# A change to a kernel

A Trainium2 kernel in Tile for eight cores. Each change is traced through the code before it is run; then its result is given, and at the end why.

## The inputs

From the reference program:

~~~python
D_MODEL = 2048
BATCH = 1
SEQ = 512
DEPTH = 2
N_MIXERS = 2
GRID_W = 64
N_META = 16
NORM_EPS = 1e-6
ATTN_HEADS = 16
ATTN_KV_HEADS = 8
ATTN_GROUP = ATTN_HEADS // ATTN_KV_HEADS
ATTN_HEAD_DIM = 128
ATTN_WIDTH = ATTN_HEADS * ATTN_HEAD_DIM
ATTN_KV_WIDTH = ATTN_KV_HEADS * ATTN_HEAD_DIM
ATTN_IN = 2 * ATTN_WIDTH + 2 * ATTN_KV_WIDTH
Q_BLOCK = 128
ROPE_THETA = 10000.0
ROPE_AXIS_DIM = ATTN_HEAD_DIM // 2
GLA_HEADS = 4
GLA_KEY_DIM = D_MODEL // 2
GLA_VALUE_DIM = D_MODEL
GLA_HEAD_K = GLA_KEY_DIM // GLA_HEADS
GLA_HEAD_V = GLA_VALUE_DIM // GLA_HEADS
GLA_GATE_RANK = 16
GLA_GATE_NORMALIZER = 16.0
GLA_CHUNK = 64
GLA_IN = 2 * GLA_KEY_DIM + 2 * GLA_VALUE_DIM + 2 * GLA_GATE_RANK
N_ATTN_LAYERS = (DEPTH + 1) // 2
N_GLA_LAYERS = DEPTH // 2
kernel_name = "hybrid_attn_gla_interleaved_encoder"
_drawn_inputs = setup_float32
def setup_float32(seed: int = 0) -> dict:
    key = jax.random.key(0)
    ks = jax.random.split(key, 13)
    f32 = jnp.float32
    nrm = lambda k, shape, scale: jax.random.normal(k, shape, f32) * scale
    return {
        "x": nrm(ks[0], (BATCH, SEQ, D_MODEL), 1.0),
        "meta_tokens": nrm(ks[1], (N_META, D_MODEL), 1.0),
        "pre_norm": 1.0 + nrm(ks[2], (DEPTH, D_MODEL), 0.02),
        "post_norm": 1.0 + nrm(ks[3], (DEPTH, D_MODEL), 0.02),
        "attn_w_in": nrm(ks[4], (N_ATTN_LAYERS, D_MODEL, ATTN_IN), D_MODEL ** -0.5),
        "attn_q_norm": 1.0 + nrm(ks[5], (N_ATTN_LAYERS, ATTN_HEAD_DIM), 0.02),
        "attn_k_norm": 1.0 + nrm(ks[6], (N_ATTN_LAYERS, ATTN_HEAD_DIM), 0.02),
        "attn_w_out": nrm(ks[7], (N_ATTN_LAYERS, ATTN_WIDTH, D_MODEL), ATTN_WIDTH ** -0.5),
        "gla_w_in": nrm(ks[8], (N_GLA_LAYERS, D_MODEL, GLA_IN), D_MODEL ** -0.5),
        "gla_gk_up": nrm(ks[9], (N_GLA_LAYERS, 2, GLA_GATE_RANK, GLA_KEY_DIM), GLA_GATE_RANK ** -0.5),
        "gla_gk_bias": nrm(ks[10], (N_GLA_LAYERS, 2, GLA_KEY_DIM), 0.1),
        "gla_o_norm": 1.0 + nrm(ks[11], (N_GLA_LAYERS, GLA_HEAD_V), 0.02),
        "gla_w_out": nrm(ks[12], (N_GLA_LAYERS, GLA_VALUE_DIM, D_MODEL), GLA_VALUE_DIM ** -0.5),
    }
def setup_float32(seed=0):
    import zlib
    import numpy as np
    out = dict(_drawn_inputs(seed))
    spreads = {}
    factors = {'attn_k_norm': 2.782, 'gla_o_norm': 4.811}
    for name, (base, spread) in spreads.items():
        noise = np.random.default_rng([zlib.crc32(name.encode()), seed]).standard_normal(out[name].shape)
        drawn = base * np.exp(spread * noise) if base else spread * noise
        out[name] = __import__('jax').numpy.asarray(drawn.astype(out[name].dtype))
    for name, factor in factors.items():
        out[name] = (out[name] * factor).astype(out[name].dtype)
    return out
def setup_inputs():
    return {k: jnp.asarray(v).astype(jnp.bfloat16) for k, v in setup_float32(0).items()}
~~~

## The kernel

This version passes the check below. Parts that the changes do not touch are left out, as marked.

~~~python
import numpy as np
import ml_dtypes
import concourse.bass as bass
from concourse import mybir
from concourse.replica_groups import get_cc_xor_peer_info
BF = mybir.dt.bfloat16
F = mybir.dt.float32
AF = mybir.ActivationFunctionType
OP = mybir.AluOpType
AX = mybir.AxisListType
GROUPS = [list(range(8))]
L = 528
EPS = 1e-6
LO = (0, 272)
WID = (272, 256)
TILES = (((16, 128, 0), (144, 128, 1), (0, 16, 4)), ((0, 128, 2), (128, 128, 3)))
OFF = (16, 144, 272, 400, 0)
def input_shard_spec():
    sh = ("core_a", "core_b", "hbm")
    return {
        "attn_w_out": (None, None, sh),
        "gla_w_out": (None, None, sh),
        "post_norm": (None, sh),
    }
def _constants():
# ... lines 26 to 44 left out
    col = np.tile(np.arange(64), 8).astype(np.float32)
# ... lines 46 to 52 left out
def kernel(tc, ins, outs):
# ... lines 54 to 62 left out
    with ExitStack() as es:
        P = es.enter_context(tc.sbuf_pool(name="persist", bufs=1))
        PS = es.enter_context(tc.psum_pool(name="psum", bufs=1))
        def big():
            return PS.tile([128, 2, 512], F, tag="big", bufs=2, name="big")
        def acc():
            return PS.tile([128, 512], F, tag="acc", bufs=2, name="acc")
        def bank(dtype=F):
            n = 512 if dtype == F else 1024
            return PS.tile([128, n], dtype, tag="bank", bufs=2, name="bank")
        def v2(ap):
            return ap.rearrange("p (a f) -> p a f", a=2)
        def half(t):
            return t[:, :, 0:264]
        pid = nc.sync.partition_id()
        hd = pid // 2
        rowsc = P.tile([42, 128], BF, name="rowsc")
        nc.scalar.dma_start(out=rowsc[0:32, :], in_=ins["pre_norm"].rearrange("a (k p) -> (a k) p", p=128))
        cfirst = P.tile([128, 384], BF, name="cfirst")
# ... lines 82 to 86 left out
        xt = P.tile([128, 4, 2048], BF, name="xt", tag="xt")
        xm = P.tile([16, 2048], BF, name="xm", tag="xm")
        W0 = P.tile([128, 16, 384], BF, name="W0", tag="W")
        W0b = P.tile([128, 16, 384], BF, name="W0b", tag="Wk")
# ... lines 91 to 93 left out
        crest = P.tile([128, 2208], BF, name="crest")
# ... lines 95 to 112 left out
        xo = P.tile([128, 4, 256], BF, name="xo")
        xom = P.tile([16, 256], BF, name="xom")
        nc.sync.dma_start(out=xo[:], in_=x_v[:, :, bass.ds(pid * 256, 256)])
        nc.sync.dma_start(out=xom[:], in_=meta_d[:, bass.ds(pid * 256, 256)])
        WO0 = P.tile([128, 16, 256], BF, name="WO0", tag="WO")
        nc.sync.dma_start(out=WO0[:], in_=wo0_d.rearrange("(k p) n -> p k n", p=128))
        w1_v = w1_d.rearrange("(k p) n -> p k n", p=128)
        WV = P.tile([128, 16, 288], BF, name="WV", tag="WV")
        nc.sync.dma_start(out=WV[:, :, 0:256], in_=w1_v[:, :, bass.ds(pid * 256 + 2048, 256)])
        nc.sync.dma_start(out=WV[:, :, 256:288], in_=w1_v[:, :, 6144:6176])
        U = P.tile([33, 512], BF, name="U")
# ... lines 124 to 127 left out
        wpb = P.tile([128, 256], BF, name="wpb")
        nc.sync.dma_start(out=wpb[:], in_=ins["post_norm"][1:2, :].to_broadcast([128, 256]))
        WQ = P.tile([128, 16, 512], BF, name="WQ", tag="xt")
# ... lines 131 to 133 left out
        WO1t = P.tile([128, 6144], BF, name="WO1", tag="W")
        WO1 = WO1t[:, 0:4096].rearrange("p (k n) -> p k n", k=16)
        GR = WO1t[:, 4096:6144].bitcast(F).rearrange("p (x j f) -> p x j f", x=2, j=2)
# ... lines 137 to 139 left out
        LNEXP = "natural_log_exp_and_others"
        nc.scalar.preload_act_table_set(LNEXP)
        epsc = P.tile([128, 1], F, name="epsc")
        nc.gpsimd.memset(epsc[:], EPS)
        cols = P.tile([128, 42], F, name="cols")
# ... lines 145 to 147 left out
        YG = [P.tile([128, 2, 8, WID[x]], BF, name=f"YG{x}", tag=f"YG{x}") for x in range(2)]
        nt = (3, 2)
        SSG = [P.tile([128, 8, nt[x]], F, name=f"SSG{x}") for x in range(2)]
        S1G = [P.tile([128, 8, nt[x]], F, name=f"S1G{x}") for x in range(2)]
        esA = ExitStack()
        A = esA.enter_context(tc.sbuf_pool(name="attn", bufs=1))
        h0 = P.tile([128, 16, L], BF, name="h0", tag="h")
        hs = P.tile([128, 16, L], BF, name="hs", tag="hs")
        ssx = A.tile([128, 5, 4], F, name="ssx")
# ... lines 157 to 159 left out
        junk = A.tile([128, 512], BF, name="junk")
# ... lines 161 to 181 left out
        cq = A.tile([128, L], BF, name="cq")
        ck = A.tile([128, L], BF, name="ck")
        nc.gpsimd.tensor_scalar(out=ck[:], in0=cosT, scalar1=cols[:, 33:34], scalar2=None, op0=OP.mult)
        nc.gpsimd.tensor_scalar(out=cq[:], in0=cosT, scalar1=cols[:, 32:33], scalar2=None, op0=OP.mult)
        swq = A.tile([128, 128], BF, name="swq")
        swk = A.tile([128, 128], BF, name="swk")
        nc.vector.tensor_scalar(out=swk[:], in0=swap, scalar1=cols[:, 33:34], scalar2=None, op0=OP.mult)
        nc.vector.tensor_scalar(out=swq[:], in0=swap, scalar1=cols[:, 32:33], scalar2=None, op0=OP.mult)
        vx = A.tile([128, 5], F, name="vx")
        nc.vector.tensor_reduce(out=vx[:], in_=ssx[:], axis=AX.X, op=OP.add)
        nc.vector.tensor_scalar(out=vx[:], in0=vx[:], scalar1=1.0 / 2048, scalar2=EPS, op0=OP.mult, op1=OP.add)
        lx = A.tile([128, 5], F, name="lx")
        nc.scalar.activation(out=lx[:], in_=vx[:], func=AF.Ln)
        rx = A.tile([128, 5], F, name="rx")
        nc.scalar.activation(out=rx[:], in_=lx[:], func=AF.Exp, scale=-0.5)
        rx2 = A.tile([128, 5], F, name="rx2")
        nc.vector.tensor_scalar(out=rx2[:], in0=rx[:], scalar1=0.5, scalar2=None, op0=OP.mult)
        rxb = A.tile([128, 5], BF, name="rxb")
        nc.vector.tensor_copy(out=rxb[:], in_=rx[:])
        ev = A.tile([128, 5], BF, name="ev")
        nc.vector.tensor_scalar(out=ev[:], in0=vx[:], scalar1=128.0 * EPS, scalar2=None, op0=OP.mult)
        def bcast_rows(dst, colsb, accumulate=False):
            for t, lo, hi, a in ((4, 0, 16, 0), (0, 0, 128, 0), (1, 0, 120, 0), (1, 120, 128, 1), (2, 0, 128, 1), (3, 0, 128, 1)):
                base = OFF[t] - a * 264
                n = 16 if t == 4 else 128
                first = t == 4 or lo == 120
                nc.tensor.matmul(dst[:, a, base + lo:base + hi], colsb[0:n, t:t + 1].to_broadcast([n, 128]), ident[0:n, lo:hi],
                                 start=first or not accumulate, stop=not accumulate, skip_group_check=accumulate)
        TA = esA.enter_context(tc.sbuf_pool(name="attn_temps", bufs=2))
        def rope_in(ps, i):
            raw = A.tile([128, L], BF, name=f"raw{i}")
            sq = A.tile([128, L], BF, name=f"sq{i}")
            for a in range(2):
                c = slice(a * 264, (a + 1) * 264)
                nc.scalar.activation(out=raw[:, c], in_=ps[a][:, 0:264], func=AF.Copy)
                nc.vector.tensor_tensor(out=sq[:, c], in0=raw[:, c], in1=raw[:, c], op=OP.mult)
            return raw, sq
        def rope(raw, sq, ctab, sw, dst):
            ms = big()
            bcast_rows(ms, ev, accumulate=True)
            for a in range(2):
                nc.tensor.matmul(ms[:, a, 0:264], ones, sq[:, a * 264:(a + 1) * 264], start=False, stop=True, skip_group_check=True)
            lg = TA.tile([128, L], F, name="lg")
            nc.scalar.activation(out=v2(lg[:]), in_=half(ms), func=AF.Ln, scale=1.0 / 128)
            nc.scalar.activation(out=lg[:], in_=lg[:], func=AF.Exp, scale=-0.5)
            sp = big()
            for a in range(2):
                nc.tensor.matmul(sp[:, a, 0:264], sw[:], raw[:, a * 264:(a + 1) * 264], start=True, stop=True)
            t1 = TA.tile([128, L], F, name="t1")
            nc.gpsimd.tensor_tensor(out=t1[:], in0=raw[:], in1=ctab[:], op=OP.mult)
            t2 = TA.tile([128, L], F, name="t2")
# ... lines 233 to 235 left out
        kT = A.tile([128, L], BF, name="kT")
        q0T = A.tile([128, L], BF, name="q0T")
        q1T = A.tile([128, L], BF, name="q1T")
# ... lines 239 to 244 left out
        def proj(col0, x):
            ps = acc()
            for k in range(16):
                nc.tensor.matmul(ps[:, 0:WID[x]], W0b[:, k, col0:col0 + 128], h0[:, k, LO[x]:LO[x] + WID[x]], start=(k == 0), stop=(k == 15))
            return ps[:, 0:WID[x]]
        vT = A.tile([128, L], BF, name="vT")
# ... lines 251 to 256 left out
        V0 = A.tile([128, 5, 128], BF, name="V0")
# ... lines 258 to 262 left out
        rxB = A.tile([128, L], F, name="rxB")
        nc.scalar.activation(out=v2(rxB[:]), in_=half(prb), func=AF.Copy)
        sg = [[A.tile([128, WID[x]], BF, name=f"sg{x}{h}") for h in range(2)] for x in range(2)]
        def gates(x):
            w, cs = WID[x], slice(LO[x], LO[x] + WID[x])
            for h in range(2):
                gr = TA.tile([128, 272], F, name="gr")
                th = TA.tile([128, 272], BF, name="th")
                nc.vector.tensor_tensor(out=gr[:, 0:w], in0=proj(128 + h * 128, x), in1=rxB[:, cs], op=OP.mult)
                tanh = nc.scalar.activation(out=th[:, 0:w], in_=gr[:, 0:w], func=AF.Tanh, scale=0.5)
                nc.vector.scalar_tensor_tensor(out=sg[x][h][:], in0=th[:, 0:w], scalar=1.0, in1=gr[:, 0:w], op0=OP.add, op1=OP.mult)
            return tanh
        SC = 128.0 ** -0.5
        PT = [A.tile([128, 5, L], BF, name=f"PT{h}") for h in range(2)]
        qT = (q0T, q1T)
        def rowmax(lhsT, n, dst):
            sc = big()
            for a in range(2):
                nc.tensor.matmul(sc[0:n, a, 0:264], lhsT, kT[:, a * 264:(a + 1) * 264], start=True, stop=True)
            nc.vector.tensor_reduce(out=dst, in_=sc[0:n, :, 0:264], axis=AX.XY, op=OP.max)
        ug = [A.tile([128, 2 * WID[x]], BF, name=f"ug{x}") for x in range(2)]
        def weights(x):
            w, cs = WID[x], slice(LO[x], LO[x] + WID[x])
            for h in range(2):
                md = A.tile([128, w], BF, name=f"md{x}{h}")
                if x == 0:
                    nc.gpsimd.memset(md[:, 0:16], 0.0)
                for i, (lo, n, t) in enumerate(TILES[x]):
                    mx = TA.tile([128, 1], F, name="mx", bufs=4)
                    rowmax(qT[h][:, OFF[t]:OFF[t] + n], n, mx[0:n, :])
                    nc.vector.tensor_scalar(out=md[0:n, lo:lo + n], in0=nident[0:n, 0:n], scalar1=mx[0:n, :], scalar2=None, op0=OP.mult)
                for sts in ((0, 1), (2, 3), (4,)):
                    p = big()
                    ns = 16 if sts[0] == 4 else 128
                    for a, st in enumerate(sts):
                        nc.tensor.matmul(p[0:ns, a, 0:w], kT[:, OFF[st]:OFF[st] + ns], qT[h][:, cs], start=True, stop=False)
                        nc.tensor.matmul(p[0:ns, a, 0:w], ones[:, 0:ns], md[:], start=False, stop=True)
                    nc.scalar.activation(out=PT[h][0:ns, sts[0]:sts[-1] + 1, cs], in_=p[0:ns, 0:len(sts), 0:w], func=AF.Exp, scale=SC)
        def pv_part(x):
            w, cs = WID[x], slice(LO[x], LO[x] + WID[x])
            for h in range(2):
# ... lines 304 to 308 left out
                rs = A.tile([128, nt[x]], F, name=f"rs{x}{h}")
# ... lines 310 to 313 left out
                hi = A.tile([128, nt[x]], BF, name=f"hi{x}{h}")
                nc.vector.tensor_copy(out=hi[:], in_=rs[:])
                lw = A.tile([128, nt[x]], BF, name=f"lw{x}{h}")
# ... lines 317 to 321 left out
                gs = TA.tile([128, 272], F, name="gs")
# ... lines 323 to 328 left out
        def colsum(dst, sq, x):
            for i, (lo, n, t) in enumerate(TILES[x]):
                for j in range(2):
                    nc.tensor.matmul(dst[0:n, i:i + 1], sq[:, j, lo:lo + n], ones[:, 0:1], start=(j == 0), stop=(j == 1))
        def stat_cols(sq, x, name):
            pool_ = P
            ssb = bank()
            colsum(ssb, sq, x)
            ss = pool_.tile([128, nt[x]], F, name=f"{name}{x}")
            if x == 0:
                nc.vector.memset(ss[:], 0.0)
                nc.vector.tensor_copy(out=ss[0:16, 2:3], in_=ssb[0:16, 2:3])
            nc.vector.tensor_copy(out=ss[:, 0:2], in_=ssb[:, 0:2])
            return ss
        def rstd_cols(src, dst, dim, name):
            l = P.tile(list(dst.shape), F, name="rl" + name)
            nc.scalar.activation(out=l[:], in_=src[:], func=AF.Ln, scale=1.0 / dim, bias=epsc[:])
            return nc.scalar.activation(out=dst[:], in_=l[:], func=AF.Exp, scale=-0.5)
        ahead = {}
        def gathered_rstd(G, x, name):
            tot = P.tile([128, nt[x]], F, name=f"tot{name}{x}")
            red = nc.vector.tensor_reduce(out=tot[:], in_=G[:].rearrange("p r t -> p t r"), axis=AX.X, op=OP.add)
            r = P.tile([128, nt[x]], F, name=f"r{name}{x}")
            rstd = rstd_cols(tot, r, 2048, f"{name}{x}")
            rb = P.tile([128, nt[x]], BF, name=f"rb{name}{x}")
# ... lines 354 to 357 left out
            rB = P.tile([128, WID[x]], BF, name=f"rB{name}{x}")
# ... lines 359 to 362 left out
        OG = [A.tile([128, 8, 2 * WID[x]], BF, name=f"OG{x}") for x in range(2)]
        yw = [P.tile([128, 2, WID[x]], BF, name=f"yw{x}") for x in range(2)]
        xoT = P.tile([128, 2, L], BF, name="xoT", tag="xoT")
        wps = P.tile([128, 2], F, name="wps")
        ys = [P.tile([128, 2 * WID[x]], BF, name=f"ys{x}") for x in range(2)]
        sqy = [P.tile([128, 2, WID[x]], BF, name=f"sqy{x}") for x in range(2)]
        def wout0_mm(x, j):
            w, py = WID[x], acc()
            for r in range(8):
                for h in range(2):
                    nc.tensor.matmul(py[:, 0:w], WO0[:, 2 * r + h, j * 128:(j + 1) * 128], OG[x][:, r, h * w:(h + 1) * w],
                                     start=(r == 0 and h == 0), stop=(r == 7 and h == 1))
            return py
        def wout0_out(x, j, py):
            w = WID[x]
            nc.vector.tensor_scalar(out=ys[x][:, j * w:(j + 1) * w], in0=py[:, 0:w], scalar1=wps[:, j:j + 1], scalar2=None, op0=OP.mult)
            nc.scalar.activation(out=sqy[x][:, j, :], in_=py[:, 0:w], func=AF.Square)
        def wout0_res(x, py):
            for j in range(2):
                nc.scalar.activation(out=yw[x][:, j, :], in_=py[j][:, 0:WID[x]], func=AF.Copy, scale=cols[:, 34 + j:35 + j])
        AG = "R p f -> S p R f"
        shared = [t[:] for t in (*OG, *SSG)] + [YG[x][:, j] for x in range(2) for j in range(2)]
# ... lines 385 to 401 left out
            def send_y(x, j):
                w = WID[x]
                cc.remote_dma_broadcast_einops(YG[x][:, j], ys[x][:, j * w:(j + 1) * w], remote_sem=sem[f"y{x}{j}"], repeat=AG)
            def send_s(x):
                ss = stat_cols(sqy[x], x, "ss")
                cc.remote_dma_broadcast_einops(SSG[x][:], ss[:], remote_sem=sem[f"s{x}"], repeat=AG)
# ... lines 408 to 433 left out
        KQ = [P.tile([128, 8, WID[x] + 256], BF, name=f"KQ{x}", tag=("Wk", "WO")[x]) for x in range(2)]
        with tc.collective(replica_groups=GROUPS, shared_outs=[t[:] for t in (*KQ, *S1G)], sems=4) as cc:
            sem = dict(zip(("t0", "t1", "k0", "k1"), cc.sems))
            esA.close()
            B = es.enter_context(tc.sbuf_pool(name="gla", bufs=1, reuse_waits="tile"))
            h1o = [B.tile([128, 2, WID[x]], BF, name=f"h1o{x}") for x in range(2)]
            sq1 = [B.tile([128, 2, WID[x]], BF, name=f"sq1{x}") for x in range(2)]
            V1 = B.tile([128, 5, 256], BF, name="V1")
            lrs = B.tile([128, 5, 32], BF, name="lrs")
            lrr = B.tile([128, 5, 32], F, name="lrr")
            r1B2 = [B.tile([128, WID[x]], F, name=f"r1B2{x}") for x in range(2)]
            lrT = B.tile([33, L], BF, name="lrT")
            g = B.tile([128, 5, 512], BF, name="g")
            T = es.enter_context(tc.sbuf_pool(name="temps", bufs=2, reuse_waits="tile"))
            h1 = P.tile([128, 16, L], BF, name="h1", tag="h")
            sgw = [B.tile([128, 2, 256], BF, name=f"sgw{x}") for x in range(2)]
            wo2 = B.tile([128, 4], F, name="wo2")
            nc.vector.tensor_scalar(out=wo2[:], in0=cols[:, 38:42], scalar1=0.5, scalar2=None, op0=OP.mult)
            nc.gpsimd.memset(lrT[32:33, :], 1.0)
            def own(x, rB):
                w = WID[x]
                for j in range(2):
                    tm = T.tile([128, 272], F, name="tmo")
                    nc.vector.tensor_tensor(out=tm[:, 0:w], in0=yw[x][:, j, :], in1=rB[:], op=OP.mult)
                    nc.vector.tensor_tensor(out=h1o[x][:, j, :], in0=tm[:, 0:w], in1=xoT[:, j, LO[x]:LO[x] + w], op=OP.add)
                nc.scalar.activation(out=sq1[x][:], in_=h1o[x][:], func=AF.Square)
                return stat_cols(sq1[x], x, "s1")
            def make_h1(x, rB, eng, r):
                w = WID[x]
                tm = T.tile([128, 2, 272], BF, name="tm" + eng.__class__.__name__)
                eng.tensor_tensor(out=tm[:, :, 0:w], in0=YG[x][:, :, r, :], in1=rB[:].unsqueeze(1).to_broadcast([128, 2, w]), op=OP.mult)
                return eng.tensor_tensor(out=h1[:, 2 * r:2 * r + 2, LO[x]:LO[x] + w], in0=tm[:, :, 0:w], in1=hs[:, 2 * r:2 * r + 2, LO[x]:LO[x] + w], op=OP.add)
            POOL_RS = (6, 7)
            def front(x, rs):
                return [make_h1(x, rpB[x], nc.vector, r) for r in rs if r not in POOL_RS]
            def front_pool(x):
                for r in POOL_RS:
                    make_h1(x, rpB[x], nc.gpsimd, r)
            def values(x):
                vt = [acc(), acc()]
                for k in range(16):
                    for i, (lo, n, t) in enumerate(TILES[x][0:2]):
                        nc.tensor.matmul(vt[i][:, 0:288], h1[:, k, OFF[t]:OFF[t] + n], WV[:, k, :], start=(k == 0), stop=(k == 15))
                return vt
            def values_1(vt, ks):
                with after(turn):
                    for k in ks:
                        for i, (lo, n, t) in enumerate(TILES[1]):
                            turn[0] = nc.tensor.matmul(vt[i][:, 0:288], h1[:, k, OFF[t]:OFF[t] + n], WV[:, k, :], start=(k == 0), stop=(k == 15))
            def meta_values():
                vt = bank()
                for k in range(16):
                    nc.tensor.matmul(vt[0:16, 0:288], h1[:, k, 0:16], WV[:, k, :], start=(k == 0), stop=(k == 15))
                return vt
            def value_evac(x, vt):
                for i, (lo, n, t) in enumerate(TILES[x]):
                    nc.vector.tensor_copy(out=lrr[0:n, t, :], in_=vt[i][0:n, 256:288])
                for i, (lo, n, t) in enumerate(TILES[x]):
                    nc.scalar.activation(out=V1[0:n, t, :], in_=vt[i][0:n, 0:256], func=AF.Copy)
            def proj_kq(x):
                w = WID[x]
                pb = big()
                ps = [pb[:, 0], pb[:, 1]]
                for a, c, lo in ((0, 128, LO[x]), (1, 0, LO[x] + w - 256)):
                    for k in range(16):
                        mm = nc.tensor.matmul(ps[a][:, 0:LO[x] + w - lo], WQ[:, k, c:c + 128], h1[:, k, lo:LO[x] + w], start=(k == 0), stop=(k == 15))
                return ps, mm
            kqs = [B.tile([128, WID[x] + 256], BF, name=f"kqs{x}") for x in range(2)]
            sent = [None, None]
            def send_kq(x, ps):
                w = WID[x]
                nc.vector.tensor_tensor(out=kqs[x][:, 0:w], in0=ps[0][:, 0:w], in1=r1B2[x][:], op=OP.mult)
                sent[x] = nc.vector.tensor_tensor(out=kqs[x][:, w:w + 256], in0=ps[1][:, 0:256], in1=r1B[x][:, w - 256:w], op=OP.mult)
                cc.remote_dma_broadcast_einops(KQ[x][:], kqs[x][:], remote_sem=sem[f"k{x}"], repeat=AG)
            turn, vl, al = [None], [None], [None]
            gps = [None, None]
            def after(last):
                return nullcontext() if last[0] is None else tc.issue_after(last[0].ins)
            def dv(fn_, **kw):
                with after(vl):
                    vl[0] = getattr(nc.vector, fn_)(**kw)
            def ac(**kw):
                with after(al):
                    al[0] = nc.scalar.activation(**kw)
            todo = [(x, d, k) for x in (1, 0) for d in range(2) for k in range(16)]
            def fill(n):
                with tc.issue_after(turn[0].ins):
                    for _ in range(n):
                        x, d, k = todo.pop(0)
                        if gps[x] is None:
                            gps[x] = acc()
                        c0, c1 = LO[x] + WID[x] - 256, LO[x] + WID[x]
                        turn[0] = nc.tensor.matmul(gps[x][:, d * 256:(d + 1) * 256], WQ[:, k, 256 + d * 128:256 + (d + 1) * 128], h1[:, k, c0:c1],
                                                   start=(k == 0), stop=(k == 15))
            def gate_in(x):
                w = WID[x]
                dv("tensor_tensor", out=GR[:, x], in0=v2(gps[x][:]), in1=r1B[x][:, w - 256:w].unsqueeze(1).to_broadcast([128, 2, 256]), op=OP.mult)
            def stats(x):
                r1[x], r1B[x] = gathered_rstd(S1G[x], x, "n")
                if x == 0:
                    square_rows(x)
            def square_rows(x):
                nc.vector.scalar_tensor_tensor(out=r1B2[x][:], in0=r1B[x][:], scalar=1.0 / 16, in1=r1B[x][:], op0=OP.mult, op1=OP.mult)
            gate_stt = []
            def gates_in(x):
                for i, (lo, n, t) in enumerate(TILES[x]):
                    nc.vector.tensor_scalar(out=lrs[0:n, t, :], in0=lrr[0:n, t, :], scalar1=r1[x][0:n, i:i + 1], scalar2=None, op0=OP.mult)
                tl = bank(BF)
                for i, (lo, n, t) in enumerate(TILES[x]):
                    turn[0] = nc.tensor.transpose(tl[0:32, lo:lo + n], lrs[0:n, t, :], ident[0:n, 0:n])
                return nc.vector.tensor_copy(out=lrT[0:32, LO[x]:LO[x] + WID[x]], in_=tl[0:32, 0:WID[x]])
            def gates_z(x):
                zz = big()
                zs = [zz[:, i] for i in range(2)]
                if x == 0:
                    zs.append(bank())
                for i, (lo, n, t) in enumerate(TILES[x]):
                    w = 256 if t == 4 else 512
                    turn[0] = nc.tensor.matmul(zs[i][0:n, 0:w], lrT[:, OFF[t]:OFF[t] + n], U[:, 0:w], start=True, stop=True)
                return zs
            def gates_out(x, zs, i, ab, part):
                lo, n, t = TILES[x][i]
                w = 256 if t == 4 else 512
                a = ab[0:n, 0:w]
                if "a" in part:
                    ac(out=a, in_=zs[i][0:n, 0:w], func=AF.Abs)
                if "e" in part:
                    ac(out=a, in_=a, func=AF.Exp, scale=-1.0)
                if "l" in part:
                    ac(out=a, in_=a, func=AF.Ln, bias=1.0)
                    gate_stt.append(nc.vector.scalar_tensor_tensor(out=g[0:n, t, 0:w], in0=zs[i][0:n, 0:w], scalar=0.0, in1=a, op0=OP.min, op1=OP.subtract))
            def abuf():
                return T.tile([128, 512], F, name="ab", bufs=3)
            def block_sums(x, m):
                b = big()
                with tc.issue_after(turn[0].ins):
                    for e in range(2):
                        for d in range(2):
                            for i in range(2):
                                turn[0] = nc.tensor.matmul(b[:, e, d * 256 + i * 128:d * 256 + (i + 1) * 128],
                                                           g[:, 2 * x + i, e * 256 + d * 128:e * 256 + (d + 1) * 128], m[e], start=True, stop=True)
                return b
            EX = [[B.tile([128, 2, 512], BF, name=f"ex{i}") for i in range(4)], None]
            GS = 1.0 / 16
            def decay(x, i, b, sign=1.0):
                ac(out=EX[x][i][:], in_=b[:], func=AF.Exp, scale=sign * GS)
            front_pool(0)
            front(0, (0, 1))
# ... lines 582 to 601 left out
            h1t = B.tile([128, 4, 256], BF, name="h1t")
# ... lines 603 to 646 left out
            def kq_1(n):
                with after(turn):
                    for a, c, k in [kq_todo.pop(0) for _ in range(n)]:
                        turn[0] = nc.tensor.matmul(pkq1[a][:, 0:256], WQ[:, k, c:c + 128], h1[:, k, LO[1]:LO[1] + 256], start=(k == 0), stop=(k == 15))
# ... lines 651 to 671 left out
        UGs = [P.tile([128, 2, 8, 256], BF, name=f"UG{x}", tag=f"YG{x}") for x in range(2)]
        UG = [UGs[t // 2][:, t % 2] for t in range(4)]
        SOG = [B.tile([128, 8, 2], F, name=f"SOG{x}") for x in range(2)]
        H1G = P.tile([128, 8, 4, 256], BF, name="H1G", tag="hs")
        SYG = [B.tile([128, 8, 1], F, name=f"SYG{t}") for t in range(4)]
# ... lines 677 to 679 left out
        def own_head(x, lo, n):
            return KQ[x][:, bass.ds(hd_v * 2, 2), lo:lo + n]
        qd = B.tile([128, 2, 2, 512], BF, name="qd")
        qp = B.tile([128, 2, 2, 512], BF, name="qp")
        ki = B.tile([128, 2, 2, 512], BF, name="ki")
        ke = B.tile([128, 2, 2, 512], BF, name="ke")
        DB = B.tile([128, 2, 2, 4], F, name="DB")
        kem = B.tile([128, 2, 16], BF, name="kem")
        def blk(tile_, e, d, n, lo=0, w=128):
            c = d * 256 + (n % 2) * 128 + lo
            return tile_[:, n // 2, e, c:c + w]
        def dd(ap):
            return ap.rearrange("p (d c) -> p d c", d=2)
        EXB = P.tile([128, 4, 2, 512], BF, name="EXB", tag="WV")
        EX[1] = [EXB[:, i] for i in range(4)]
        def entry_decays(x):
            b = block_sums(x, full)
            for e in range(2):
                last = 127 if e == 0 else 0
                ac(out=DB[:, x, e, :], in_=b[:, e, :].rearrange("p (m s) -> p m s", m=4)[:, :, last], func=AF.Exp, scale=GS)
            decay(x, 1, b)
        def chunk_decays(x):
            b = block_sums(x, tri)
            decay(x, 2, b, -1.0)
            decay(x, 3, b)
        hd_p = nc.gpsimd.partition_id() // 2
        def decayed(dst, x, i, lo, pool_=False):
            if pool_:
                src = KQ[x][:, bass.ds(hd_p * 2, 2), lo:lo + 256].unsqueeze(1).to_broadcast([128, 2, 2, 256])
                nc.gpsimd.tensor_tensor(out=dst[:, x].rearrange("p e (d c) -> p e d c", d=2), in0=src, in1=EX[x][i][:].rearrange("p e (d c) -> p e d c", d=2), op=OP.mult)
                return
            src = own_head(x, lo, 256).unsqueeze(1).to_broadcast([128, 2, 2, 256])
            dv("tensor_tensor", out=dst[:, x].rearrange("p e (d c) -> p e d c", d=2), in0=src, in1=EX[x][i][:].rearrange("p e (d c) -> p e d c", d=2), op=OP.mult)
        ST = B.tile([128, 2, 4, 2, 256], BF, name="ST")
        keT = {}
        KT = P.tile([128, 2, 512], BF, name="KT", tag="xoT")
        def step_keys(steps, slot):
            tk = bank(BF)
            with after(turn):
                for i, (e, n) in enumerate(steps):
                    for d in range(2):
                        turn[0] = nc.tensor.transpose(tk[:, i * 256 + d * 128:i * 256 + (d + 1) * 128], blk(ke, e, d, n), ident)
                    keT[e, n] = KT[:, slot, i * 256:(i + 1) * 256]
            dv("tensor_copy", out=KT[:, slot, :], in_=tk[:, 0:512])
        us = {}
        def step_mm(e, n):
            u = us[e, n] = bank()
            with after(turn):
                for d in range(2):
                    turn[0] = nc.tensor.matmul(u[:, d * 256:(d + 1) * 256], keT[e, n][:, d * 128:(d + 1) * 128], V1[:, n, :], start=True, stop=True)
        def step_add(e, n):
            nxt = n + 1 if e == 0 else n - 1
            u = us[e, n]
            if e == 1 and n == 3:
                ac(out=ST[:, 1, nxt, :, :], in_=v2(u[:]), func=AF.Copy)
            else:
                for d in range(2):
                    dv("scalar_tensor_tensor", out=ST[:, e, nxt, d, :], in0=ST[:, e, n, d, :], scalar=DB[:, n // 2, e, d * 2 + n % 2:d * 2 + n % 2 + 1],
                       in1=u[:, d * 256:(d + 1) * 256], op0=OP.mult, op1=OP.add)
        ths = {}
        def gate(x):
            ths[x] = T.tile([128, 2, 256], BF, name="th1", tag="sqo")
            ac(out=ths[x][:], in_=GR[:, x], func=AF.Tanh, scale=0.5)
        def gate_out(x):
            dv("scalar_tensor_tensor", out=sgw[x][:], in0=ths[x][:], scalar=1.0, in1=GR[:, x], op0=OP.add, op1=OP.mult)
# ... lines 745 to 758 left out
        def masked(x, sc):
            pm = B.tile([128, 2, 256], BF, name=f"pm{x}", tag=f"sq1{x}")
            dv("tensor_tensor", out=pm[:], in0=sc[:, :, 0:256], in1=mask2.unsqueeze(1).to_broadcast([128, 2, 256]), op=OP.mult)
            return pm
        def outputs(n, pm):
            ot = bank() if n == 3 else acc()
            with after(turn):
                for j in range(2):
                    js = slice(j * 128, (j + 1) * 128)
                    o = ot[:, js]
                    nc.tensor.matmul(o, V1[:, n, js], pm[:, n % 2, 0:128], start=True, stop=False)
                    nc.tensor.matmul(o, V1[:, n, js], pm[:, n % 2, 128:256], start=False, stop=False)
                    terms = [(0, d) for d in range(2)] + ([(1, d) for d in range(2)] if n < 3 else [])
                    for i, (e, d) in enumerate(terms):
                        turn[0] = nc.tensor.matmul(o, ST[:, e, n, d, js], blk(qp, e, d, n), start=False, stop=(i == len(terms) - 1))
            return ot[:, 0:256].rearrange("p (j t) -> p j t", j=2)
        sqo = {}
        uo = B.tile([128, 4, 256], BF, name="uo")
        def send_out(n, oc):
            x, i = n // 2, n % 2
            dv("tensor_tensor", out=uo[:, n].rearrange("p (j t) -> p j t", j=2), in0=oc, in1=sgw[x][:, :, i * 128:(i + 1) * 128], op=OP.mult)
            cu.remote_dma_broadcast_einops(UG[n], uo[:, n], remote_sem=cu.sems[n], repeat=AG)
            sqo[n] = T.tile([128, 2, 128], BF, name=f"sqo{i}", tag="tmo")
            ac(out=sqo[n][:], in_=oc, func=AF.Square)
        def out_sums(x):
            ssb = bank()
            with after(turn):
                for i in range(2):
                    for j in range(2):
                        turn[0] = nc.tensor.matmul(ssb[:, i:i + 1], sqo[2 * x + i][:, j, :], ones[:, 0:1], start=(j == 0), stop=(j == 1))
            return ssb
        def send_sums(x, ssb):
            so = B.tile([128, 2], F, name=f"so{x}")
            dv("tensor_copy", out=so[:], in_=ssb[:, 0:2])
            cu.remote_dma_broadcast_einops(SOG[x][:], so[:], remote_sem=cu.sems[4 + x], repeat=AG)
        vl[0] = gate_stt[2]
        decayed(ke, 0, 0, WID[0] - 256)
        bm = bank()
        with after(turn):
            for d in range(2):
                turn[0] = nc.tensor.matmul(bm[:, d * 16:d * 16 + 16], g[0:16, 4, d * 128:(d + 1) * 128], maskB[0:16, 0:16], start=True, stop=True)
        em = B.tile([128, 2, 16], BF, name="em")
        ac(out=em[:], in_=v2(bm[:, 0:32]), func=AF.Exp, scale=GS)
        with after(al):
            nc.scalar.preload_act_table_set("exp_and_others")
        dv("tensor_tensor", out=kem[:], in0=own_head(0, 0, 16), in1=em[:], op=OP.mult)
        fill(12)
        entry_decays(0)
        decayed(qp, 0, 1, WID[0], True)
        step_keys(((0, 0), (0, 1)), 0)
        fill(3)
        tkm = bank(BF)
        with after(turn):
            for d in range(2):
                turn[0] = nc.tensor.transpose(tkm[0:16, d * 128:(d + 1) * 128], kem[:, d, :], ident)
        kemT = B.tile([16, 256], BF, name="kemT")
        dv("tensor_copy", out=kemT[:], in_=tkm[0:16, 0:256])
        fill(4)
        u = bank()
        with after(turn):
            for d in range(2):
                turn[0] = nc.tensor.matmul(u[:, d * 256:(d + 1) * 256], kemT[:, d * 128:(d + 1) * 128], V1[0:16, 4, :], start=True, stop=True)
        ac(out=ST[:, 0, 0, :, :], in_=v2(u[:]), func=AF.Copy)
        decay(1, 0, block_sums(1, rest))
        step_mm(0, 0)
        fill(8)
        step_add(0, 0)
        step_mm(0, 1)
        decayed(ke, 1, 0, WID[1] - 256)
        entry_decays(1)
        decayed(qp, 1, 1, WID[1], True)
        step_add(0, 1)
        fill(8)
        chunk_decays(1)
        gate_in(1)
        fill(4)
        step_keys(((1, 3), (0, 2)), 1)
        step_keys(((1, 2), (1, 1)), 0)
        fill(6)
        step_mm(0, 2)
        step_mm(1, 3)
        step_add(1, 3)
        gate(1)
        decayed(ki, 1, 2, WID[1] - 256)
        step_add(0, 2)
        chunk_decays(0)
        decayed(qd, 0, 3, WID[0], True)
        decayed(qd, 1, 3, WID[1])
        fill(4)
        step_mm(1, 2)
        step_add(1, 2)
        sc = scores(1)
        pm1 = masked(1, sc)
        gate_out(1)
        decayed(ki, 0, 2, WID[0] - 256)
        fill(5)
        step_mm(1, 1)
        ch.wait_inc(ch.sems[0], 16, acquire=[H1G[:]])
        esH.close()
        YFs = [P.tile([128, 2, 8, 256], BF, name=f"YF{x}", tag=("Wk", "WO")[x]) for x in range(2)]
        YF = [YFs[t // 2][:, t % 2] for t in range(4)]
        esU = ExitStack()
        cu = esU.enter_context(tc.collective(replica_groups=GROUPS, shared_outs=UG + YF + [t[:] for t in (*SOG, *SYG)], sems=14))
        ot2 = outputs(2, pm1)
        send_out(2, ot2)
        ot3 = outputs(3, pm1)
        step_add(1, 1)
        send_out(3, ot3)
        fill(len(todo))
        gate_in(0)
        gate(0)
        with after(al):
            nc.scalar.preload_act_table_set(LNEXP)
        pm0 = masked(0, scores(0))
        gate_out(0)
        send_sums(1, out_sums(1))
        ot0 = outputs(0, pm0)
        send_out(0, ot0)
        ot1 = outputs(1, pm0)
        send_out(1, ot1)
        def residual(t, dst):
            with after(turn):
                for c in range(2):
                    turn[0] = nc.tensor.matmul(dst[c], ident, H1G[:, 2 * c:2 * c + 2, t, :], start=True, stop=False)
            return dst
        pa = big()
        res = {2: residual(2, [pa[:, 0], pa[:, 1]])}
        for n in (2, 3):
            cu.wait_inc(cu.sems[n], 16, acquire=[UG[n]])
        cu.wait_inc(cu.sems[5], 16, acquire=[SOG[1][:]])
        ssy = [B.tile([128, 1], F, name=f"ssy{t}") for t in range(4)]
        ysb = B.tile([128, 4, 256], BF, name="ysb")
        yy = P.tile([128, 4, 256], F, name="yy", tag="h")
        OT = P.tile([128, 4, 2048], BF, name="OT", tag="xt")
        ro = [B.tile([128, 4, 2], F, name=f"ro{x}") for x in range(2)]
        DG = [B.tile([128, 128], BF, name=f"DG{t}") for t in range(4)]
        ps = [None] * 4
        def alloc(t):
            if t:
                b = [bank(), bank()] if t == 3 else [acc(), acc()]
                ps[t] = [b[h // 2][:, (h % 2) * 256:(h % 2 + 1) * 256] for h in range(4)]
            else:
                b = big()
                ps[t] = [b[:, h // 2, (h % 2) * 256:(h % 2 + 1) * 256] for h in range(4)]
        def project(t):
            i = t % 2
            with after(turn):
                for h in range(4):
                    for k in range(4 * h, 4 * h + 4):
                        j = k % 2
                        turn[0] = nc.tensor.matmul(ps[t][h], UG[t][:, k // 2, j * 128:(j + 1) * 128], WO1[:, k, :], start=(k == 4 * h), stop=(k == 4 * h + 3))
        def head_scales(x):
            toto = B.tile([128, 4, 2], F, name=f"toto{x}")
            sog = SOG[x][:].rearrange("p (h i) t -> p h i t", i=2)
            dv("tensor_tensor", out=toto[:], in0=sog[:, :, 0, :], in1=sog[:, :, 1, :], op=OP.add)
            with after(al):
                al[0] = rstd_cols(toto, ro[x], 512, f"o{x}")
        def first_head(t):
            ac(out=yy[:, t, :], in_=ps[t][0], func=AF.Copy, scale=ro[t // 2][:, 0, t % 2:t % 2 + 1])
        alloc(2)
        project(2)
        head_scales(1)
        send_sums(0, out_sums(0))
        alloc(3)
        project(3)
        first_head(2)
        first_head(3)
        for n in (0, 1):
            cu.wait_inc(cu.sems[n], 16, acquire=[UG[n]])
        cu.wait_inc(cu.sems[4], 16, acquire=[SOG[0][:]])
        def add_head(t, h):
            x, i = t // 2, t % 2
            y = yy[:, t, :]
            dv("scalar_tensor_tensor", out=y, in0=ps[t][h], scalar=ro[x][:, h, i:i + 1], in1=y, op0=OP.mult, op1=OP.add)
        def weigh(t):
            if t >= 2:
                nc.gpsimd.tensor_tensor(out=ysb[:, t, :], in0=yy[:, t, :], in1=wpb[:], op=OP.mult)
            else:
                dv("tensor_tensor", out=ysb[:, t, :], in0=yy[:, t, :], in1=wpb[:], op=OP.mult)
        def squares(t):
            jk = T.tile([128, 256], BF, name="jk", tag="keT")
            ac(out=jk[:], in_=yy[:, t, :], func=AF.Square, accum_out=ssy[t][:])
        def send(t):
            cu.remote_dma_broadcast_einops(SYG[t][:], ssy[t][:], remote_sem=cu.sems[6 + t], repeat=AG)
            cu.remote_dma_broadcast_einops(YF[t], ysb[:, t, :], remote_sem=cu.sems[10 + t], repeat=AG)
        def arrive(t):
            cu.wait_inc(cu.sems[6 + t], 16, acquire=[SYG[t][:]])
            cu.wait_inc(cu.sems[10 + t], 16, acquire=[YF[t]])
        ry = [B.tile([128, 1], F, name=f"ry{t}") for t in range(4)]
        def scale(t, diag=True):
            toty = B.tile([128, 1], F, name=f"toty{t}")
            dv("tensor_reduce", out=toty[:], in_=SYG[t][:].rearrange("p r o -> p o r"), axis=AX.X, op=OP.add)
            with after(al):
                al[0] = rstd_cols(toty, ry[t], 2048, f"y{t}")
            if diag:
                ac(out=DG[t][:], in_=ident, func=AF.Copy, scale=ry[t][:])
        def scaled(t, cs):
            with after(turn):
                for c in cs:
                    turn[0] = nc.tensor.matmul(res[t][c], DG[t][:], YF[t][:, 2 * c:2 * c + 2, :], start=False, stop=True)
        def evac(t, cs):
            for c in cs:
                ac(out=OT[:, t, c * 512:(c + 1) * 512], in_=res[t][c], func=AF.Copy)
        def direct(t, cs):
            for c in cs:
                dv("scalar_tensor_tensor", out=OT[:, t, c * 512:(c + 1) * 512].rearrange("p (r f) -> p r f", r=2),
                   in0=YF[t][:, 2 * c:2 * c + 2, :], scalar=ry[t][:], in1=H1G[:, 2 * c:2 * c + 2, t, :], op0=OP.mult, op1=OP.add)
        def store(t, lo, hi):
            nc.sync.dma_start(out=out_d[t * 128:(t + 1) * 128, lo * 512:hi * 512], in_=OT[:, t, lo * 512:hi * 512])
        def more(t, cs, dst):
            with after(turn):
                for c, d in zip(cs, dst):
                    res[t][c] = d
                    turn[0] = nc.tensor.matmul(d, ident, H1G[:, 2 * c:2 * c + 2, t, :], start=True, stop=False)
        def two():
            p = big()
            return [p[:, 0], p[:, 1]]
        for t in (0, 1, 3):
            res[t] = {}
        res[2] = dict(enumerate(res[2]))
        for t in (2, 3):
            for h in (1, 2, 3):
                add_head(t, h)
            squares(t)
            weigh(t)
            send(t)
        head_scales(0)
        alloc(0)
        project(0)
        alloc(1)
        project(1)
        arrive(2)
        first_head(0)
        scale(2)
        first_head(1)
        add_head(0, 1)
        add_head(0, 2)
        add_head(1, 1)
        add_head(0, 3)
        squares(0)
        add_head(1, 2)
        weigh(0)
        send(0)
        add_head(1, 3)
        scaled(2, (0, 1))
        evac(2, (0,))
        squares(1)
        weigh(1)
        arrive(3)
        send(1)
        more(2, (2, 3), two())
        scaled(2, (2, 3))
        scale(3, False)
        evac(2, (1, 2, 3))
        store(2, 0, 4)
        direct(3, (0, 1))
        arrive(0)
        arrive(1)
        esU.close()
        more(0, (0, 1), [bank()[:], bank()[:]])
        scale(0)
        scaled(0, (0, 1))
        direct(3, (2, 3))
        store(3, 0, 4)
        more(1, (0, 1), [acc()[:], acc()[:]])
        scale(1)
        scaled(1, (0, 1))
        direct(0, (2, 3))
        evac(0, (0, 1))
        store(0, 0, 4)
        direct(1, (2, 3))
        evac(1, (0, 1))
        store(1, 2, 4)
        store(1, 0, 2)
~~~

## The check

Each version is built for the chip and then run in the instruction-level simulator with its race detector on. The run must end, and the outputs must be finite and agree with the reference within bounds. A version can fail by a data race, a semaphore race, a deadlock, NaN or inf, wrong values, a read of memory that it has not written, or a refusal by the build. The simulator fills memory that was never written with NaN and refuses most reads of bytes that still belong to an earlier tile. Tile gives a tile its slot at its first write; tiles of one tag take their slots in the order in which the code first writes them, while other ready work may be reordered; a deadlock over slots is found when the kernel is built.

## Change 1, to the kernel above

~~~diff
--- before.py
+++ after.py
@@ -990,42 +990,42 @@
         arrive(2)
         first_head(0)
         scale(2)
-        first_head(1)
         add_head(0, 1)
         add_head(0, 2)
-        add_head(1, 1)
+        first_head(1)
         add_head(0, 3)
+        scale(3, False)
         squares(0)
-        add_head(1, 2)
         weigh(0)
         send(0)
-        add_head(1, 3)
         scaled(2, (0, 1))
         evac(2, (0,))
+        add_head(1, 1)
+        add_head(1, 2)
+        more(2, (2, 3), two())
+        scaled(2, (2, 3))
+        evac(2, (1,))
+        add_head(1, 3)
         squares(1)
         weigh(1)
         arrive(3)
         send(1)
-        more(2, (2, 3), two())
-        scaled(2, (2, 3))
-        scale(3, False)
-        evac(2, (1, 2, 3))
+        evac(2, (2, 3))
         store(2, 0, 4)
-        direct(3, (0, 1))
+        direct(3, (0, 1, 2, 3))
+        store(3, 0, 4)
         arrive(0)
         arrive(1)
         esU.close()
         more(0, (0, 1), [bank()[:], bank()[:]])
         scale(0)
         scaled(0, (0, 1))
-        direct(3, (2, 3))
-        store(3, 0, 4)
         more(1, (0, 1), [acc()[:], acc()[:]])
-        scale(1)
-        scaled(1, (0, 1))
         direct(0, (2, 3))
         evac(0, (0, 1))
         store(0, 0, 4)
+        scale(1)
+        scaled(1, (0, 1))
         direct(1, (2, 3))
         evac(1, (0, 1))
         store(1, 2, 4)
~~~

### Trace

1. The diff is one hunk, inside the tail after `arrive(2)`.
 - `first_head(1)` moves behind `add_head(0, 2)`; `add_head(1, 1..3)` move later. They touch `yy[:, 1, :]`, `ps[1]` (tag "acc") and `ro[0]`.
 - `scale(3, False)` moves from after `arrive(3)` to before `squares(0)`. It touches `SYG[3]`, `toty3`, `ry[3]`, `rly3`.
 - `more(2, (2, 3), two())` and `scaled(2, (2, 3))` move before `squares(1)`. They touch a "big" tile, `DG[2]`, `YF[2]`.
 - `evac(2, (1, 2, 3))` splits into `(1,)` and, after `send(1)`, `(2, 3)`.
 - `direct(3, ...)` becomes one call of four, with `store(3, 0, 4)` before `arrive(0)`.
 - `more(1, ...)` stays while `scale(1)`, `scaled(1, (0, 1))` move behind `store(0, 0, 4)`.

2. Row 1 accumulation. Is `yy[:, 1, :]` still written before it is added to? `first_head(1)` writes it; `add_head(1, 1)`, `(1, 2)`, `(1, 3)` follow in that order, then `squares(1)` and `weigh(1)` read it. Row 0 likewise has heads 0, 1, 2, 3 before `squares(0)`. Each head is added once. Closed.

3. `scale(3, False)`. Its first instruction is `dv("tensor_reduce", out=toty[:], in_=SYG[t][:].rearrange("p r o -> p o r"), ...)` with t = 3. Who writes `SYG[3]`, 8 columns of [128, 1]? Only `send(3)` on the eight cores: `cu.remote_dma_broadcast_einops(SYG[t][:], ssy[t][:], remote_sem=cu.sems[6 + t], repeat=AG)`, which counts on `sems[9]`. The tile is listed in `shared_outs` of `cu`.

4. Which wait orders those writes before the read? `arrive(3)` has `cu.wait_inc(cu.sems[6 + t], 16, acquire=[SYG[t][:]])`, so `sems[9]` reaching 16. In the new order the calls are `arrive(2)`, `scale(2)`, `add_head(0, 1..3)`, `scale(3, False)`, `squares(0)`, ..., `squares(1)`, `weigh(1)`, `arrive(3)`. The read is traced ahead of the acquire of its own tile.

5. Could an earlier wait cover it? `arrive(2)` waits on `sems[8]` and `sems[12]` and acquires `SYG[2]` and `YF[2]` only. Earlier waits are `sems[0..5]`. Could the order of the sends cover it, tile 3 being sent after tile 2? That points the wrong way: tile 2 landing says nothing of tile 3, sent later. The Trainium skill's DMA page says that nothing orders DMAs across engines and that only the full completion count shows that data has landed. The local `send(3)` precedes the read in program order, but seven of the eight columns come from other cores, whose progress no local instruction establishes. `dv` adds only `issue_after` edges on the Vector queue, which are not waits on a remote write.

6. Could Tile's own tracking add the wait? The acquire that publishes `SYG[3]` is traced later, so it can only be ordered after this read; it cannot hold the read back. The read and the peers' writes to the same SBUF bytes are unordered. If the read comes first it sees bytes never filled; if it comes late the values are right but the accesses still conflict.

7. Remaining PSUM. Does `two()` block? "big" has 2 slots: `pa` (`res[2][0]`, `res[2][1]`) and the tile of `alloc(0)`. The latter's readers, `first_head(0)` and `add_head(0, 1..3)`, precede `two()`. `pa` needs `evac(2, (0,))` and `evac(2, (1,))`; the second is traced after `more(2, ...)`, but its input comes from `scaled(2, (0, 1))`, and its `al` predecessor is not behind `more`. So no cycle with either slot.

8. `more(1, ...)` takes two "acc" tiles; `ps[1]`, their former holder, is last read by `add_head(1, 3)`, earlier. `scaled(1, (0, 1))` still follows `scale(1)`, which writes `DG[1]`, and precedes `evac(1, (0, 1))`. `direct(1, ...)` follows `scale(1)`. Closed.

9. `direct(3, (0, 1, 2, 3))` reads `YF[3]` after `arrive(3)` acquired it, and `H1G` acquired much earlier; it fills all 2048 columns of `OT[:, 3]` before `store(3, 0, 4)`. `evac(2, ...)` fills chunks 0 to 3 before `store(2, 0, 4)`. Closed.

10. Weighing. The one fault is the `tensor_reduce` of `SYG[3]` ahead of `sems[9]`. The missing order holds on every schedule, whereas a read of unfilled bytes depends on arrival time. The forecast is a data race on `SYG[3]` between the remote writes and the local read, with a read of unwritten memory as second possibility.

Verdict before the run: it fails with a data race (chance of passing: 4 in 100).

### Result

The version failed with a data race.

~~~text
concourse.bass_interp.WorkerRaceCondition: Worker process crashed during simulation: 1 (exit code 1), 3 (exit code 1), 6 (exit code 1)
Worker 1 raised bass_rust.RaceCondition: Multi-core race on SYG3_1533: prior op issued by core 0, current op issued by core 0 (detected on core 0)
READ(SYG3_1533) without proper synchronization with prior op WRITE(SYG3_1533) that updates collective_0_88 to 34, but this READ only waited on collective_0_88 >= 32.
Prior Instruction I-1957 :  PL RemoteDMABroadcastHostgenTriggerAnt wait:S[Activation_88]>=124 out=[dt.float32@SYG3_1533_set:[[8, 128], [1, 8]]] in=[dt.float32@ssy3_1875_set:[[1, 128], [1, 1]]] contiguous_bytes=4 remote_sem=101 remote_sem_name=collective_0_88 local_sem_update=SyncUpdate(sync_type='semaphore', id=128, ant_name='DMAHOSTGEN1_88', update_mode='sem-add-imm', update_value=16, update_reg=None) src_stride_d=0 src_stride_i=262144 src_stride_j=0 dst_stride_s=4 dst_stride_i=262144 dst_stride_j=0 dim_i=128 dim_j=1 dst_shared=False cce=0 cce_dtype=0 replica_group_size=8 port_peer_only=False [cut]
Current Instruction I-2013 : DVE TensorReduce wait:S[DMAHOSTGEN1_88]>=112 out=[dt.float32@toty3_2012_set:[[1, 128], [1, 1]]] in=[dt.float32@SYG3_1533_set:[[8, 128], [1, 1], [1, 8]]] op=AluOpType.add axis=AxisListType.X  update:S[DVE_88]++1 layer=timed_kernel
Prior Instruction Traceback:
File "kernel.py", line 984, in kernel
send(t)
File "kernel.py", line 942, in send
cu.remote_dma_broadcast_einops(SYG[t][:], ssy[t][:], remote_sem=cu.sems[6 + t], repeat=AG)
~~~

## Trying a fix

Steps 3 to 6 found it. I-2013 is the reduce in scale(3, False); I-1957 is core 0's send(3) of SYG3, raising collective_0_88 from 32 to 34. The read waited for 32, without the 16 that arrive(3) announces. The acquire must be traced first.

~~~diff
--- before.py
+++ after.py
@@ -995,4 +995,5 @@
         first_head(1)
         add_head(0, 3)
+        arrive(3)
         scale(3, False)
         squares(0)
@@ -1009,5 +1010,4 @@
         squares(1)
         weigh(1)
-        arrive(3)
         send(1)
         evac(2, (2, 3))
~~~

The reduce of SYG[3] now follows its acquire, so it waits for all 16 counts; YF[3] stays acquired before direct(3, ...). The added risk is that the Vector queue is held before row 0 is finished. Each core issues send(3) without needing row 0, so no circle of cores appears. PSUM holders are unchanged: two() can take the slot freed by add_head(0, 3). A hidden slot or order fault remains possible but unlikely. Chance of passing: 88 in 100.

The patched version passed the check.

The pass confirms that acquiring `SYG[3]` before the reduce is enough in the simulator, and that no slot or order fault hid behind the race; the patched version was not run on a chip. The patch cures the fault and keeps `scale(3, False)` early. Its price is that `weigh(0)`, which `send(0)` needs, and the later `dv` calls now queue behind a reduce that waits for the peers. Moving `scale(3, False)` behind `arrive(3)` was the other place.

## Why change 1 failed

A `wait_inc` executes nothing by default. It declares that the semaphore will gain a count, and this core's later accesses to the buffers named in `acquire=` wait for it; this is settled from the tools' source. Before the change, `arrive(3)` stood ahead of `scale(3, False)` and protected its read.

On a chip the harm would be real. I-2013 has no wait on the peers' counts, and the Trainium skill's DMA page says that only the full completion count shows that data has landed. The sum can take bytes that have not arrived, and `ry[3]` then scales output rows wrongly (not run).

The trace in hindsight. The forecast was right, and by the right cause. Steps 4 and 5 decided it: the read is traced ahead of the acquire of its own tile, and no earlier acquire covers `SYG[3]`.

Step 5 has a false phrase: "`arrive(2)` waits on `sems[8]` and `sems[12]`". The call executes nothing. It declares the counts and holds later accesses to `SYG[2]` and `YF[2]`. The conclusion stands. The phrase "Earlier waits are `sems[0..5]`" makes the same slip, and a declaration simply does not bind an access traced before it.

Step 5 argued from the seven peers' columns. The reported pair is core 0's own write, which the message shows is not covered either.

The result confirms step 6's answer that Tile's tracking does not add the wait for the remote counts. Step 10's second possibility, unwritten memory, was not the first report. Steps 7 and 8 found no slot cycle, and the patched version, which keeps those lines, agrees.

To carry over. When a statement that reads or writes a tile filled by remote broadcasts is moved earlier, check that the `wait_inc` whose `acquire=` covers the bytes it touches still stands before it, or that the statement is ordered after something else that waited for that count. An acquire of a sibling tile on another semaphore, or the core's own send with `repeat=`, does not cover it.
